# A change to a kernel

A Trainium2 kernel in raw Bass. Each change is traced through the code before it is run; then its result is given, and at the end why.

## The inputs

From the reference program:

~~~python
D_MODEL = 1024
BATCH = 1
SEQ = 512
DEPTH = 1
CONV_WIDTH = 512
CONV_KERNEL = 31
N_HEADS = 8
QK_NOPE_DIM = 64
QK_ROPE_DIM = 32
V_HEAD_DIM = 64
Q_LORA_RANK = 384
KV_LORA_RANK = 256
ROPE_THETA = 10000.0
Q_BLOCK = 128
QK_HEAD_DIM = QK_NOPE_DIM + QK_ROPE_DIM
MLA_WIDTH = N_HEADS * V_HEAD_DIM
D_FF = 2816
FFN_KERNEL = 3
N_BRANCHES = 2
NORM_EPS = 1e-6
IN_SPLITS = (2 * CONV_WIDTH, Q_LORA_RANK, KV_LORA_RANK, QK_ROPE_DIM, N_BRANCHES * D_MODEL)
D_IN = 2 * CONV_WIDTH + Q_LORA_RANK + KV_LORA_RANK + QK_ROPE_DIM + N_BRANCHES * D_MODEL
ATT_HEADS = 8
ATT_HEAD_DIM = 128
KV_LATENT = 256
IDX_HEADS = 8
IDX_DIM = 64
TOPK_MAX = 256
ATT_SCALE = ATT_HEAD_DIM ** -0.5
INDEX_SCALE = (IDX_HEADS ** -0.5) * (IDX_DIM ** -0.5)
DN_HEADS = 8
DN_DK = 128
DN_DV = 128
CONV_WIDTH_2 = 4
CHUNK = 64
N_GROUPS = 4
EXPERTS_PER_GROUP = 8
N_EXPERTS = N_GROUPS * EXPERTS_PER_GROUP
EXPERT_TOPK = 2
EXPERT_FF = 512
MOE_BLOCK = 128
LN_EPS = 1e-5
RMS_EPS = 1e-6
N_IN = sum(COL_SIZES)
def setup_inputs(seed=0):
    out = dict(first_inputs(seed))
    for name, value in second_inputs(seed + 1).items():
        if name != "x":
            out[name + "_2"] = value
    return out
def setup_inputs(seed=0):
    import zlib
    import numpy as np
    out = dict(_drawn_inputs(seed))
    spreads = {}
    factors = {'norm1_g': 4.662,
     'conv_dw_b': 3.056,
     'conv_ln_g': 4.217,
     'conv_ln_b': 4.872,
     'b_conv_out': 3.364,
     'q_norm_g': 8.0,
     'kv_norm_g': 8.0,
     'norm2_g': 3.224,
     'ffn_dw_b': 3.06,
     'b_ada_2': 3.941,
     'kv_norm_g_2': 8.0,
     'dn_norm_g_2': 26.552}
    for name, (base, spread) in spreads.items():
        noise = np.random.default_rng([zlib.crc32(name.encode()), seed]).standard_normal(out[name].shape)
        drawn = base * np.exp(spread * noise) if base else spread * noise
        out[name] = jnp.asarray(drawn.astype(out[name].dtype))
    for name, factor in factors.items():
        out[name] = (out[name] * factor).astype(out[name].dtype)
    return out
~~~

## The kernel

This version passes the check below. Parts that the changes do not touch are left out, as marked.

~~~python
from contextlib import ExitStack
import numpy as np
import concourse.bass as bass
from concourse import mybir
ACT = mybir.ActivationFunctionType
ALU = mybir.AluOpType
AX = mybir.AxisListType
F32 = mybir.dt.float32
I32 = mybir.dt.int32
U32 = mybir.dt.uint32
P = 128
S = 512
# ... lines 13 to 15 left out
CW, CK = 512, 31
CT = CW // P
HPAD = CK // 2
# ... lines 19 to 21 left out
FT = FF // P
# ... lines 23 to 43 left out
    def job(self, name, i, engine, blocks=None, shared=None):
# ... lines 45 to 69 left out
def plan_first(p):
# ... lines 71 to 73 left out
    for t in range(CT):
        p.job("cgate", t, "act", column_blocks("w_in", D, span(CW + t * P)))
        p.job("cval", t, "dve", column_blocks("w_in", D, span(t * P)))
# ... lines 77 to 167 left out
VECS = {}
def vec_layout():
    at = 0
    for name, n in (("norm1_g", 8), ("conv_dw_w", CT * CK), ("conv_dw_b", CT), ("conv_ln_g", CT),
                    ("conv_ln_b", CT), ("b_conv_out", 8), ("q_norm_g", 3), ("kv_norm_g", 2),
# ... lines 173 to 176 left out
        VECS[name] = (at, n)
# ... lines 178 to 180 left out
def vec_array(inputs):
    out = np.zeros((P, NVEC), np.float32)
    def put(name, a):
        at, n = VECS[name]
# ... lines 185 to 187 left out
    for name, n in (("norm1_g", 8), ("conv_dw_b", CT), ("conv_ln_g", CT), ("conv_ln_b", CT),
# ... lines 189 to 192 left out
    put("conv_dw_w", inputs["conv_dw_w"][0].reshape(CK, CT, P).transpose(2, 1, 0).reshape(P, -1))
# ... lines 194 to 205 left out
class Core:
    def __init__(self, nc, ctx, plan, args):
# ... lines 208 to 214 left out
        self.vecs = self.sb("vecs", [P, NVEC])
# ... lines 216 to 230 left out
    def sem(self, name):
        if name not in self.sems:
            self.sems[name] = self.ctx.enter_context(self.nc.semaphore(name))
        return self.sems[name]
    def vec(self, name, i=0):
        at = VECS[name][0] + i
        return self.vecs[:, at:at + 1]
    def view(self, at, *shape):
        n = int(np.prod(shape))
        assert at + n <= ARENA, (at, n)
        v = self.arena[:, at:at + n]
        if len(shape) == 2:
            return v.rearrange("p (a b) -> p a b", a=shape[0])
        if len(shape) == 3:
            return v.rearrange("p (a b c) -> p a b c", a=shape[0], b=shape[1])
        return v
# ... lines 247 to 254 left out
    def put_away(self, name, i):
        who, value = self.plan.emptied[name, i]
        return self.sem("emptied_" + who), value
# ... lines 258 to 268 left out
X_, H_, BIG_ = 0, 4096, 8192
U_ = BIG_ + FT * S
CV_ = U_ + CT * (S + CK - 1)
C_ = CV_ + CT * S
# ... lines 273 to 276 left out
O_ = TMP_ + 6 * S
# ... lines 278 to 283 left out
def first_pe(c, pe):
    x, h = c.view(X_, DT, S), c.view(H_, DT, S)
    qn, kvn = c.view(C_, 3, S), c.view(C_ + 3 * S, 2, S)
    qT, kT, v = c.view(BIG_, H1, S), c.view(BIG_ + 4096, H1, S), c.view(BIG_ + 8192, TT, S)
# ... lines 288 to 290 left out
    cv, mg, act = c.view(CV_, CT, S), c.view(BIG_, DT, S), c.view(BIG_, FT, S)
# ... lines 292 to 295 left out
            pe.wait_ge(*c.bank_free(name, i))
        bank, at = c.bank(name, i), c.plan.first[name, i]
        for k in range(tiles):
            if k == 0 or (at + k) % CHUNK == 0:
                pe.wait_ge(*c.landed(at + k))
            if ready:
                pe.wait_ge(c.sem(ready), k + 1)
            m = pe.matmul(bank, c.weight(at + k), rhs(k), start=k == 0, stop=k == tiles - 1)
        m.then_inc(c.sem("job_done"), 1)
    def column_sum(name, k, tiles):
        if k == 0 and c.reused(name, 0):
            pe.wait_ge(*c.bank_free(name, 0))
        squares[0] += 1
        pe.wait_ge(c.sem("squares"), squares[0])
        m = pe.matmul(c.bank(name, 0), c.ones[:, :], sq[:, k % 4, :], start=k == 0, stop=k == tiles - 1)
        m.then_inc(c.sem("job_done") if k == tiles - 1 else sq_used, 1)
    def column_sums(name, tiles):
        for k in range(tiles):
            column_sum(name, k, tiles)
    pe.wait_ge(c.sem("constants"), 2)
    column_sums("ss1", DT)
    pe.wait_ge(c.sem("h1"), DT)
    for t in range(CT):
        gemm("cgate", t, lambda k: h[:, k, :], DT)
        gemm("cval", t, lambda k: h[:, k, :], DT)
    for t in range(3):
        gemm("qc", t, lambda k: h[:, k, :], DT)
    for t in range(2):
        gemm("kvc", t, lambda k: h[:, k, :], DT)
    column_sums("ssq", 3)
    gemm("kr", 0, lambda k: h[:, k, :], DT)
    column_sums("sskv", 2)
    for i in range(H1):
        gemm("uq", i, lambda k: qn[:, k, :], 3, ready=None if i else "qn")
    pe.wait_ge(c.sem("kvn"), 2)
    for i in range(H1 // 2):
        gemm("uk", i, lambda k: kvn[:, k, :], 2)
    for t in range(TT):
        pe.wait_ge(*c.bank_free("v", t))
        bank = c.bank("v", t)
        pe.wait_ge(*c.landed(c.plan.first["v", t]))
        for k in range(2):
            m = pe.matmul(bank, kvn[:, k, t * P:(t + 1) * P],
                          c.weight(c.plan.first["v", t] + 4 * k, 4), start=k == 0, stop=k == 1)
        m.then_inc(c.sem("job_done"), 1)
    n = H1 * TT
    pe.wait_ge(c.sem("kr_spread"), H1)
    pe.wait_ge(*c.put_away("v", TT - 1))
    for i in range(n + 2):
        if i < n:
            hd, t = i // TT, i % TT
            pe.wait_ge(*c.bank_free("sc", i))
            bank = c.bank("sc", i)
            pe.wait_ge(*c.put_away("uq", hd))
            pe.wait_ge(*c.put_away("uk", hd // 2))
            pe.matmul(bank, qT[0:96, hd, t * P:(t + 1) * P], kT[0:96, hd, :], start=True, stop=True) \
                .then_inc(c.sem("job_done"), 1)
        if 1 <= i <= n:
            pe.wait_ge(*c.bank_free("pt", i - 1))
            bank = c.bank("pt", i - 1)
            pe.wait_ge(*c.put_away("sc", i - 1))
            for k in range(TT):
                m = pe.transpose(bank[:, k * P:(k + 1) * P], prob[:, (i - 1) % 2, k * P:(k + 1) * P], c.ident[:, :])
            m.then_inc(c.sem("job_done"), 1)
        if i >= 2:
            j = i - 2
            hd = j // TT
            pe.wait_ge(*c.bank_free("pv", j))
            bank = c.bank("pv", j)
            pe.wait_ge(*c.put_away("pt", j))
            for k in range(TT):
                m = pe.matmul(bank[:, 0:VD], probT[:, j % 2, k, :], v[:, k, hd * VD:(hd + 1) * VD],
                              start=k == 0, stop=k == TT - 1)
            m.then_inc(c.sem("job_done"), 1)
    for t in range(TT):
        pe.wait_ge(*c.bank_free("ot", t))
        bank = c.bank("ot", t)
        pe.wait_ge(*c.put_away("pv", n - TT + t))
        for j in range(TT):
            m = pe.transpose(bank[:, j * P:(j + 1) * P], o[:, t, j * P:(j + 1) * P], c.ident[:, :])
# ... lines 376 to 382 stand in the diff
    for t in range(DT):
        gemm("g1", t, lambda k: h[:, k, :], DT)
        if t == 0:
            column_sums("cvar", CT)
        gemm("g2", t, lambda k: h[:, k, :], DT)
        gemm("co", t, lambda k: cv[:, k, :], CT, ready=None if t else "cn")
        pe.wait_ge(*c.put_away("ot", TT - 1))
        gemm("mo", t, lambda k: oT[:, k, :], TT)
    pe.wait_ge(*c.put_away("mo", DT - 1))
    for t in range(DT):
        gemm("wo", t, lambda k: mg[:, k, :], DT)
        if t >= 2:
            column_sum("ss2", t - 2, DT)
    for k in (DT - 2, DT - 1):
        column_sum("ss2", k, DT)
    for t in range(FT):
        gemm("fg", t, lambda k: h[:, k, :], DT, ready=None if t else "h2")
        gemm("fu", t, lambda k: h[:, k, :], DT)
    pe.wait_ge(c.sem("act"), FT)
    for t in range(DT):
        gemm("fd", t, lambda k: act[:, k, :], FT)
        if t >= 2:
            column_sum("ssf", t - 2, DT)
    for k in (DT - 2, DT - 1):
        column_sum("ssf", k, DT)
def first_act(c, a):
    x, h = c.view(X_, DT, S), c.view(H_, DT, S)
    qc, kvc, kr = c.view(C_, 3, S), c.view(C_ + 3 * S, 2, S), c.view(C_ + 5 * S, S)
    qT, kT, v = c.view(BIG_, H1, S), c.view(BIG_ + 4096, H1, S), c.view(BIG_ + 8192, TT, S)
    sq, tmp, rstd = c.view(SQ_, 4, S), c.view(TMP_, 6, S), c.view(RS_, S)
    prob, probT = c.view(TMP_, 2, S), c.view(TMP_ + 2 * S, 2, S)
    o, oT, cv = c.view(O_, TT, S), c.view(C_, TT, S), c.view(CV_, CT, S)
    nmax, rsum = c.view(SM_, 4), c.view(SM_ + 4, 4)
    eps = c.cons[:, 0:1]
    used = [0]
    def squares(source, tiles, before=lambda k: None, tables=False):
        for k in range(tiles):
            if tables and k == tiles - 1:
                a.activation(nmax[:, 3:4], eps, ACT.Sqrt)
            before(k)
            if k >= 4:
                used[0] += 1
                a.wait_ge(c.sem("squares_used"), used[0])
            a.activation(sq[:, k % 4, :], source(k), ACT.Square).then_inc(c.sem("squares"), 1)
        used[0] += tiles - 1 - max(tiles - 4, 0)
    def root(name, width, out=None):
        a.wait_ge(*c.finished(name, 0))
        bank = c.bank(name, 0)
        a.activation(rstd if out is None else out, bank, ACT.Sqrt, bias=eps, scale=1.0 / width) \
            .then_inc(c.emptied("act", name, 0), 1)
    a.wait_ge(c.sem("vectors"), 16)
    a.wait_ge(c.sem("constants"), 2)
    for k in range(2):
        a.wait_ge(c.sem(f"x{k}"), 16)
    squares(lambda k: x[:, k, :], DT)
    a.wait_ge(c.sem("angle"), 1)
    a.activation(c.view(TAB_, S)[64:P], c.view(TAB_, S)[64:P], ACT.Sin).then_inc(c.sem("table"), 1)
    root("ss1", D)
    for t in range(CT):
        a.wait_ge(*c.finished("cgate", t))
        bank = c.bank("cgate", t)
        if t >= 2:
            a.wait_ge(*c.put_away("cval", t - 2))
        a.activation(tmp[:, t % 2, :], bank, ACT.Sigmoid).then_inc(c.emptied("act", "cgate", t), 1)
    for t in range(3):
        a.wait_ge(*c.finished("qc", t))
        bank = c.bank("qc", t)
        a.activation(sq[:, t, :], bank, ACT.Square).then_inc(c.sem("squares"), 1)
        a.activation(qc[:, t, :], bank, ACT.Copy).then_inc(c.emptied("act", "qc", t), 1)
    used[0] += 2
    a.wait_ge(c.sem("h1"), DT)
    for t in range(2):
        a.wait_ge(*c.finished("kvc", t))
        bank = c.bank("kvc", t)
        a.activation(kvc[:, t, :], bank, ACT.Copy).then_inc(c.emptied("act", "kvc", t), 1)
    root("ssq", QR)
    a.drain()
    for t in range(2):
        a.activation(sq[:, t, :], kvc[:, t, :], ACT.Square).then_inc(c.sem("squares"), 1)
    used[0] += 1
# ... lines 463 to 505 left out
    squares(lambda k: cv[:, k, :], CT, lambda k: a.wait_ge(c.sem("centred"), k + 1))
# ... lines 507 to 510 left out
    for k in range(CT):
        a.wait_ge(c.sem("scaled"), k + 1)
        a.activation(cv[:, k, :], cv[:, k, :], ACT.Silu, bias=c.vec("conv_ln_b", k), scale=c.vec("conv_ln_g", k)) \
            .then_inc(c.sem("cn"), 1)
    for t in range(DT):
        if t:
            a.wait_ge(*c.finished("g1", t))
            bank = c.bank("g1", t)
            if t >= 2:
                a.wait_ge(*c.put_away("co", t - 2))
            a.activation(tmp[:, t % 2, :], bank, ACT.Sigmoid).then_inc(c.emptied("act", "g1", t), 1)
        a.wait_ge(*c.finished("g2", t))
        bank = c.bank("g2", t)
        if t >= 2:
            a.wait_ge(*c.put_away("mo", t - 2))
        a.activation(tmp[:, 2 + t % 2, :], bank, ACT.Sigmoid).then_inc(c.emptied("act", "g2", t), 1)
    modulation_act(c, a)
    squares(lambda k: x[:, k, :], DT, lambda k: a.wait_ge(*c.put_away("wo", k)), True)
    a.wait_ge(c.sem("scaled"), CT)
    root("ss2", D)
    for t in range(FT):
        for j, name in enumerate(("fg", "fu")):
            f = t + j * FT
            a.wait_ge(*c.finished(name, t))
            bank = c.bank(name, t)
            if t >= 2:
                a.wait_ge(c.sem("act"), t - 1)
            w = VECS["ffn_dw_w"][0] + 3 * f
            a.activation(tmp[:, 2 * (t % 2) + j, :], bank, ACT.Identity, bias=c.vec("ffn_dw_b", f),
                         scale=c.vecs[:, w + 1:w + 2]).then_inc(c.sem("middle_tap"), 1)
        a.wait_ge(*c.put_away("fg", t))
        a.activation(tmp[:, 2 * (t % 2), :], tmp[:, 2 * (t % 2), :], ACT.Silu).then_inc(c.sem("gate_silu"), 1)
    squares(lambda k: x[:, k, :], DT, lambda k: a.wait_ge(*c.put_away("fd", k)), True)
    a.wait_ge(c.sem("h2"), DT)
    root("ssf", D)
def first_dve(c, v):
    x, h = c.view(X_, DT, S), c.view(H_, DT, S)
    qc, kvc, kr = c.view(C_, 3, S), c.view(C_ + 3 * S, 2, S), c.view(C_ + 5 * S, S)
    qT = c.view(BIG_, H1, S)
    u, cv = c.view(U_, CT, S + CK - 1), c.view(CV_, CT, S)
    tmp, rstd, tab = c.view(TMP_, 6, S), c.view(RS_, S), c.view(TAB_, S)
    rstd_kv = c.view(TMP_ + 2 * S, S)
    probT, o = c.view(TMP_ + 2 * S, 2, S), c.view(O_, TT, S)
    mg, act = c.view(BIG_, DT, S), c.view(BIG_, FT, S)
    nmax, rsum, rinv = c.view(SM_, 4), c.view(SM_ + 4, 4), c.view(SM_ + 8, 4)
    def rows_times_root(out, source, gain, tiles, name, root):
        for k in range(tiles):
            v.scalar_tensor_tensor(out[:, k, :], source[:, k, :], c.vec(gain, k), root, ALU.mult, ALU.mult) \
                .then_inc(c.sem(name), 1)
    v.wait_ge(c.sem("vectors"), 16)
    v.wait_ge(c.sem("positions"), 16)
    ang, turns = tmp[64:P, 0, :], tmp[64:P, 1, :]
    v.tensor_copy(turns, c.view(TMP_ + 2 * S, S)[64:P].bitcast(I32))
    v.drain()
    v.tensor_scalar(ang, turns, c.vec("freq")[64:P], None, ALU.mult)
    v.drain()
    v.tensor_scalar(turns, ang, 1.0 / TWO_PI, c.vec("turn")[64:P], ALU.mult, ALU.add)
    v.drain()
    v.tensor_scalar(turns, turns, 12582912.0, None, ALU.add)
    v.drain()
    v.tensor_scalar(turns, turns, -12582912.0, None, ALU.add)
    v.drain()
    for part in (6.28125, 0.0019340515136718750, 1.2556138e-6):
        v.scalar_tensor_tensor(ang, turns, -part, ang, ALU.mult, ALU.add)
        v.drain()
    v.tensor_scalar(ang, ang, c.vec("phase")[64:P], float(np.float32(3.1415925)), ALU.add, ALU.min)
    v.drain()
    v.tensor_scalar(tab[64:P], ang, -float(np.float32(3.1415925)), None, ALU.max).then_inc(c.sem("angle"), 1)
    v.wait_ge(c.sem("x0"), 16)
    v.wait_ge(c.sem("x1"), 16)
    v.wait_ge(*c.put_away("ss1", 0))
    v.reciprocal(rstd, rstd)
    v.drain()
    rows_times_root(h, x, "norm1_g", DT, "h1", rstd)
    v.wait_ge(c.sem("pads"), 1)
    for t in range(CT):
        v.wait_ge(*c.finished("cval", t))
        bank = c.bank("cval", t)
        v.wait_ge(*c.put_away("cgate", t))
        v.tensor_tensor(u[:, t, HPAD:HPAD + S], bank, tmp[:, t % 2, :], ALU.mult) \
            .then_inc(c.emptied("dve", "cval", t), 1)
# ... lines 592 to 598 stand in the diff
                    v.tensor_scalar(cv[:, t, :], u[:, t, 0:S], w, c.vec("conv_dw_b", t), ALU.mult, ALU.add)
                else:
                    m = v.scalar_tensor_tensor(cv[:, t, :], u[:, t, j:j + S], w, cv[:, t, :], ALU.mult, ALU.add)
                    if j == CK - 1:
                        m.then_inc(c.sem("conv"), 1)
            v.drain()
            yield
    taps = conv_taps()
    def rotate(bank, out, scale):
        v.scalar_tensor_tensor(out[64:96], bank[64:96], scale, tab[64:96], ALU.mult, ALU.mult)
        m = v.scalar_tensor_tensor(tmp[64:96, 5, :], bank[96:P], scale, tab[96:P], ALU.mult, ALU.mult)
        return m
    for _ in range(12):
        next(taps)
    v.wait_ge(c.sem("table"), 1)
    v.wait_ge(*c.put_away("ssq", 0))
    v.reciprocal(rstd, rstd)
    v.drain()
    rows_times_root(qc, qc, "q_norm_g", 3, "qn", rstd)
    v.wait_ge(*c.finished("kr", 0))
    bank = c.bank("kr", 0)
    rotate(bank, kr, 1.0).then_inc(c.emptied("dve", "kr", 0), 1)
    v.drain()
    v.tensor_tensor(kr[64:96], kr[64:96], tmp[64:96, 5, :], ALU.add).then_inc(c.sem("kr_turned"), 1)
    v.wait_ge(*c.put_away("sskv", 0))
    v.reciprocal(rstd_kv, rstd_kv)
    v.drain()
    rows_times_root(kvc, kvc, "kv_norm_g", 2, "kvn", rstd_kv)
    for i in range(H1):
        v.wait_ge(*c.finished("uq", i))
        bank = c.bank("uq", i)
        v.wait_ge(c.sem("q_plain"), i + 1)
        rotate(bank, qT[:, i, :], (NOPE + ROPE) ** -0.5)
        v.drain()
        v.tensor_tensor(qT[64:96, i, :], qT[64:96, i, :], tmp[64:96, 5, :], ALU.add) \
            .then_inc(c.emptied("dve", "uq", i), 1)
        v.drain()
        next(taps)
    n = H1 * TT
    for i in range(n + 2):
        if i < n:
            v.wait_ge(*c.finished("sc", i))
            bank = c.bank("sc", i)
            v.tensor_reduce(nmax[:, i % 4:i % 4 + 1], bank, AX.X, ALU.max, negate=True).then_inc(c.sem("nmax"), 1)
        if 1 <= i <= n and i % 2 == 0:
            j = i - 1
            v.wait_ge(*c.finished("pt", j))
            bank = c.bank("pt", j)
            if j >= 2:
                v.wait_ge(*c.finished("pv", j - 2))
            v.tensor_copy(probT[:, j % 2, :], bank).then_inc(c.emptied("dve", "pt", j), 1)
        if i >= 2:
            j = i - 2
            hd, t = j // TT, j % TT
            v.wait_ge(*c.put_away("sc", j))
            v.reciprocal(rinv[:, j % 4:j % 4 + 1], rsum[:, j % 4:j % 4 + 1])
            v.drain()
            v.wait_ge(*c.finished("pv", j))
            bank = c.bank("pv", j)
            v.tensor_scalar(o[:, t, hd * VD:(hd + 1) * VD], bank[:, 0:VD], rinv[:, j % 4:j % 4 + 1], None, ALU.mult) \
                .then_inc(c.emptied("dve", "pv", j), 1)
        if i % 2 == 0:
            next(taps, None)
    for _ in taps:
        pass
    v.wait_ge(*c.put_away("cmean", 0))
    for k in range(CT):
        v.tensor_tensor(cv[:, k, :], cv[:, k, :], tmp[:, 4, :], ALU.subtract).then_inc(c.sem("centred"), 1)
    v.wait_ge(*c.put_away("cvar", 0))
    v.reciprocal(rstd, rstd)
    v.drain()
    for k in range(CT):
        v.tensor_tensor(cv[:, k, :], cv[:, k, :], rstd, ALU.mult).then_inc(c.sem("scaled"), 1)
    v.wait_ge(*c.put_away("ot", TT - 1))
    for t in range(DT):
        v.wait_ge(*c.finished("co", t))
        bank = c.bank("co", t)
        v.wait_ge(*c.put_away("g1", t))
        v.scalar_tensor_tensor(mg[:, t, :], bank, c.vec("b_conv_out", t), tmp[:, t % 2, :], ALU.add, ALU.mult) \
            .then_inc(c.emptied("dve", "co", t), 1)
        v.wait_ge(*c.finished("mo", t))
        bank = c.bank("mo", t)
        v.wait_ge(*c.put_away("g2", t))
        v.tensor_tensor(tmp[:, 4, :], bank, tmp[:, 2 + t % 2, :], ALU.mult)
        v.drain()
        v.tensor_tensor(mg[:, t, :], mg[:, t, :], tmp[:, 4, :], ALU.add).then_inc(c.emptied("dve", "mo", t), 1)
        v.drain()
    for t in range(DT):
        v.wait_ge(*c.finished("wo", t))
        bank = c.bank("wo", t)
        v.tensor_tensor(x[:, t, :], x[:, t, :], bank, ALU.add).then_inc(c.emptied("dve", "wo", t), 1)
    v.wait_ge(*c.put_away("ss2", 0))
    v.reciprocal(rstd, rstd)
    v.drain()
    rows_times_root(h, x, "norm2_g", DT, "h2", rstd)
    ada = modulation(c, v)
    for t in range(FT):
        for j, name in enumerate(("fg", "fu")):
            f = t + j * FT
            w = VECS["ffn_dw_w"][0] + 3 * f
            out = tmp[:, 2 * (t % 2) + j, :]
            v.wait_ge(*c.finished(name, t))
            bank = c.bank(name, t)
            v.wait_ge(c.sem("middle_tap"), 2 * t + j + 1)
            v.scalar_tensor_tensor(out[:, 1:S], bank[:, 0:S - 1], c.vecs[:, w:w + 1], out[:, 1:S], ALU.mult, ALU.add)
            v.drain()
            v.scalar_tensor_tensor(out[:, 0:S - 1], bank[:, 1:S], c.vecs[:, w + 2:w + 3], out[:, 0:S - 1],
                                   ALU.mult, ALU.add).then_inc(c.emptied("dve", name, t), 1)
        v.drain()
        v.wait_ge(c.sem("gate_silu"), t + 1)
        v.tensor_tensor(act[:, t, :], tmp[:, 2 * (t % 2), :], tmp[:, 2 * (t % 2) + 1, :], ALU.mult) \
            .then_inc(c.sem("act"), 1)
        for _ in range(MOD_TILES * (t + 1) // FT - MOD_TILES * t // FT):
            next(ada, None)
    for _ in ada:
        pass
    for t in range(DT):
        v.wait_ge(*c.finished("fd", t))
        bank = c.bank("fd", t)
        v.tensor_tensor(x[:, t, :], x[:, t, :], bank, ALU.add).then_inc(c.emptied("dve", "fd", t), 1)
    v.wait_ge(*c.put_away("ssf", 0))
    v.reciprocal(rstd, rstd)
    v.drain()
    for k in range(DT):
        v.scalar_tensor_tensor(h[:, k, :], x[:, k, :], c.cons[:, 4 + k:5 + k], rstd, ALU.mult, ALU.mult) \
# ... lines 724 to 729 stand in the diff
        g.tensor_copy(kT[64:96, h, :], kr[64:96]).then_inc(c.sem("kr_spread"), 1)
HA, AD = 8, 128
CKV = 256
IH, ID = 8, 64
TOPK = 128
ATT_SCALE = AD ** -0.5
INDEX_SCALE = IH ** -0.5 * ID ** -0.5
DH = 8
NE, NG, EG, EF = 32, 4, 8, 512
SLOTS = 64
OVER = 16
NB = NE + OVER
ALPHA = 2.0 ** 0.25
LN_EPS = 1e-5
SET_ASIDE = -1e30
FUTURE = -1e38
TAKEN = -3e38
C_QA = 0
C_CK = C_QA + HA * AD
C_QI = C_CK + CKV
C_KI = C_QI + IH * ID
C_WI = C_KI + ID
C_DN = C_WI + IH
C_A = C_DN + 3 * D
C_B = C_A + DH
C_Z = C_B + DH
C_G = C_Z + D
DC_ORDER = tuple(range(8, 16)) + tuple(range(8)) + tuple(range(16, 24))
BLK = 32
def decays_at(i):
    return {10: (0, 2), 11: (4, 6), 12: (1, 3), 13: (5, 7)}.get(i, ())
def queries_at(i):
    return {13: (0, 2), 14: (4, 6), 16: (1, 3), 17: (5, 7)}.get(i, ())
def place(b):
    return b // 2 + 4 * (b % 2)
def plan_second(p):
    w = "w_in_2"
    p.job("ki", 0, "act", column_blocks(w, D, ("pair", C_KI, C_KI)))
    for t in range(4):
        p.job("qi", t, "act", column_blocks(w, D, span(C_QI + t * P)))
    p.align(8)
    small = p.weights(column_blocks(w, D, ("small",)))
    for t in range(TT):
        p.job("sm", t, "act", shared=(small, 8))
    for t in range(2):
        p.job("ck", t, "act", column_blocks(w, D, span(C_CK + t * P)))
    p.job("ssck", 0, "act")
    for i in range(3 * IH):
        p.job("is", i, "act")
    for h in range(HA):
        p.job("qa", h, "act", column_blocks(w, D, span(C_QA + h * P)))
    for h in range(HA):
        p.job("kh", h, "act", [("w_uk_2", h * 2 + k, ("head",)) for k in range(2)])
    for f in range(2):
        p.align(8)
        v = p.weights([("w_uv_2", (4 * f + j) * 2 + k, ("head",)) for k in range(2) for j in range(4)])
        for t in range(TT):
            p.job("vh", f * TT + t, "act", shared=(v, 8))
    n = HA * TT
    for i in range(n + 2):
        if i < n:
            p.job("s2", i, "dve")
        if 1 <= i <= n:
            p.job("p2", i - 1, "act")
        if i >= 2:
            p.job("o2", i - 2, "dve")
            if (i - 2) % HA == HA - 1:
                for f in range(2):
                    p.job("y2", (i - 2) // HA * 2 + f, "act")
    for i, t in enumerate(DC_ORDER):
        p.job("dc", t, "dve", column_blocks(w, D, span(C_DN + t * P)))
        if 2 <= i < 18:
            p.job("l2", DC_ORDER[i - 2], "act")
        if i == 3:
            p.job("G", 0, "act")
        for b in decays_at(i):
            p.job("gb", b, "act")
            p.job("kk", b, "dve")
        for b in queries_at(i):
            p.job("qk", b, "dve")
# ... lines 810 to 1158 left out
def second_act(c, a):
# ... lines 1160 to 1166 left out
    sem = c.sem
# ... lines 1168 to 1255 left out
    for i, t in enumerate(DC_ORDER):
        a.wait_ge(*c.finished("dc", t))
        bank = c.bank("dc", t)
        w = VECS["conv_w_2"][0] + 4 * t
        if i >= 16:
            a.wait_ge(c.sem("q_decayed"), i - 15)
        a.activation(qkv[:, t, :], bank, ACT.Copy, scale=c.vecs[:, w + 3:w + 4]).then_inc(sem("last_tap"), 1)
# ... lines 1263 to 1360 left out
def second_dve(c, v):
# ... lines 1362 to 1366 left out
    sm, sem = c.small, c.sem
# ... lines 1368 to 1379 left out
    for k in range(2):
        v.scalar_tensor_tensor(ck[:, k, :], ck[:, k, :], c.vec("kv_norm_g_2", k), rstd, ALU.mult, ALU.mult) \
# ... lines 1382 to 1493 left out
    def block_inverses():
# ... lines 1495 to 1500 left out
        for r in range(BLK - 1):
            n, w = BLK - 1 - r, r + 1
            now = product[:, 0:n * w].rearrange("p (a b) -> p a b", a=n)
            rows = inv[:, r + 1:, 0:w]
            v.tensor_tensor(now, lower[:, r, r + 1:].unsqueeze(2).to_broadcast([P, n, w]),
                            inv[:, r, 0:w].unsqueeze(1).to_broadcast([P, n, w]), ALU.mult)
            v.drain()
            v.tensor_tensor(rows, rows, now, ALU.subtract)
# ... lines 1509 to 1516 left out
    for i, t in enumerate(DC_ORDER):
# ... lines 1518 to 1524 left out
        w = VECS["conv_w_2"][0] + 4 * t
        for s in (1, 2, 3):
            m = v.scalar_tensor_tensor(qkv[:, t, s:S], bank[:, 0:S - s], c.vecs[:, w + 3 - s:w + 4 - s],
# ... lines 1528 to 1625 left out
    for b in range(2 * TT):
# ... lines 1627 to 1629 left out
        v.scalar_tensor_tensor(q[:, g0:g0 + 4, t * P:(t + 1) * P], wide(bank), c.vec("dn_norm_g_2"),
# ... lines 1631 to 1658 left out
    for k in range(DT):
        v.scalar_tensor_tensor(x[:, k, :], x[:, k, :], c.vec("ln_g_2", k), rs, ALU.mult, ALU.mult)
    v.drain()
    for k in range(DT):
        v.tensor_scalar(x[:, k, :], x[:, k, :], c.vec("ln_b_2", k), None, ALU.add)
# ... lines 1664 to 1733 left out
ADA_ = U_
MOD_TILES = 6 * D // P
def modulation(c, v):
# ... lines 1737 to 1745 left out
    v.wait_ge(c.sem("vectors"), 16)
    at, n = VECS["b_ada_2"]
    v.tensor_tensor(c.mod[:, :], c.mod[:, :], c.vecs[:, at:at + n], ALU.add)
# ... lines 1749 to 1752 left out
    at, n = VECS["norm_f_g"]
    v.tensor_tensor(c.cons[:, 4:4 + DT], c.mod[:, 8:16], c.vecs[:, at:at + n], ALU.mult).then_inc(c.sem("mod"), 1)
# ... lines 1755 to 1854 left out
    be = T(RT_BE, OVER + 1)
# ... lines 1856 to 2198 left out
def constants_pool(c, g):
    g.memset(c.cons[:, 0:1], EPS)
    g.memset(c.view(U_, CT * (S + CK - 1)), 0.0).then_inc(c.sem("pads"), 1)
# ... lines 2202 to 2205 left out
def program(nc, plan, args):
    with ExitStack() as ctx:
# ... lines 2208 to 2239 left out
        def _(sp):
# ... lines 2241 to 2243 left out
            sp.dma_start(c.vecs[:, :], args["vecs"]).then_inc(c.sem("vectors"), 16)
# ... lines 2245 to 2253 left out
def kernel(**inputs):
# ... lines 2255 to 2259 left out
    arrays = {
        "xT": inputs["x"][0].T.reshape(DT, P, S).transpose(1, 0, 2),
        "vecs": vec_array(inputs),
# ... lines 2263 to 2282 left out
~~~

## The check

Each version is built for the chip and then run in the instruction-level simulator with its race detector on. The run must end, and the outputs must be finite and agree with the reference within bounds. A version can fail by a data race, a semaphore race, a deadlock, NaN or inf, wrong values, a read of memory that it has not written, or a refusal by the build. The simulator fills memory that was never written with NaN and refuses most reads of bytes that still belong to an earlier tile.

## Change 1, to the kernel above

~~~diff
--- before.py
+++ after.py
@@ -376,7 +376,8 @@
         m.then_inc(c.sem("job_done"), 1)
     pe.wait_ge(*c.bank_free("cmean", 0))
     bank = c.bank("cmean", 0)
-    pe.wait_ge(c.sem("conv"), CT)
+    pe.wait_ge(c.sem("conv"), CT - 1)
+    pe.wait_ge(c.sem("conv_last"), 1)
     for k in range(CT):
         m = pe.matmul(bank, c.ones[:, :], cv[:, k, :], start=k == 0, stop=k == CT - 1)
     m.then_inc(c.sem("job_done"), 1)
@@ -592,7 +593,7 @@
     v.drain()
     def conv_taps():
         for j in range(CK):
-            for t in range(CT):
+            for t in range(CT - 1):
                 w = VECS["conv_dw_w"][0] + t * CK + j
                 w = c.vecs[:, w:w + 1]
                 if j == 0:
@@ -724,6 +725,20 @@
             .then_inc(c.sem("final_scaled"), 1)
     rows_times_root(x, x, "norm_f_g", DT, "block1", rstd)
 def first_pool(c, g):
+    u, cv = c.view(U_, CT, S + CK - 1), c.view(CV_, CT, S)
+    t = CT - 1
+    g.wait_ge(c.sem("vectors"), 16)
+    g.wait_ge(*c.put_away("cval", t))
+    for j in range(CK):
+        w = VECS["conv_dw_w"][0] + t * CK + j
+        w = c.vecs[:, w:w + 1]
+        if j == 0:
+            m = g.tensor_scalar(cv[:, t, :], u[:, t, 0:S], w, c.vec("conv_dw_b", t), ALU.mult, ALU.add)
+        else:
+            m = g.scalar_tensor_tensor(cv[:, t, :], u[:, t, j:j + S], w, cv[:, t, :], ALU.mult, ALU.add)
+        if j < CK - 1:
+            g.drain()
+    m.then_inc(c.sem("conv_last"), 1)
     kT, kr = c.view(BIG_ + 4096, H1, S), c.view(C_ + 5 * S, S)
     g.wait_ge(c.sem("kr_turned"), 1)
     for h in range(H1):
~~~

### Trace

1. Hunks in order.
- `first_pe`, cmean: `wait_ge(conv, CT)` becomes `wait_ge(conv, CT - 1)` plus a new `wait_ge(conv_last, 1)`. The matmuls still read `cv[:, 0..3, :]`.
- `conv_taps` (vector engine): `range(CT)` becomes `range(CT - 1)`, so t = 0, 1, 2. It touches `u`, `cv` and `conv`.
- `first_pool`: a new chain of 31 instructions for t = 3 on `u[:, 3, :]`, `cv[:, 3, :]` and `c.vecs`. It waits on `vectors` and on `put_away("cval", 3)`, drains between taps, and increments `conv_last`. It stands before the `kr_turned` wait.

2. Semaphore counts. CW = 512 and P = 128, so CT = 4.
- In `conv_taps`, `if j == CK - 1: m.then_inc(c.sem("conv"), 1)` runs at j = 30 for t = 0, 1, 2. `conv` ends at 3, and the tensor engine waits for 3.
- `m.then_inc(c.sem("conv_last"), 1)` stands after the Pool loop. There `m` is the j = 30 instruction, so the value goes from 0 to 1 once, against a wait for 1.
- Each semaphore has one incrementing engine, and neither printed wait can be met early by another source.

Does anything else still wait for `conv` to reach 4? The printed lines have only this one wait. Left-out lines, such as those of the DMA queue, cannot be judged.

3. Shapes and taps. S = 512, so a row of `u` has 542 columns.
- At j = 0: `tensor_scalar(cv[:, 3, :], u[:, 3, 0:512], w, bias)`.
- At j = 15: it reads `u[:, 3, 15:527]`, the centred window, since HPAD = 15.
- At j = 30: it reads `u[:, 3, 30:542]`, exactly the row's end.
- The weight column is `VECS["conv_dw_w"][0] + 93 + j`, so 93 to 123 of the 124. That matches `reshape(CK, CT, P).transpose(2, 1, 0)`, which lays columns out as t * 31 + j. The bias is `conv_dw_b` column 3.

The formula and operand order equal those of the vector loop, so tile 3 gets the same convolution.

4. Who writes `u[:, 3]` before Pool reads it?
- `constants_pool` zeroes all of `u` and increments `pads`. The vector engine waits for `pads`, then writes `u[:, t, 15:527]` with an increment of `emptied("dve", "cval", t)`.
- Pool waits on `put_away("cval", 3)`. The plan gives `cval` to `"dve"`, and the same form is used by the scalar engine with t - 2. The wait covers the vector engine's write.
- The pad columns were written by Pool itself before `pads`, and that increment precedes the vector write. So the margins are ordered through `pads` and then `emptied_dve`.
- `c.vecs` is covered by `wait_ge(vectors, 16)`, whose DMA increments by 16.

All bytes read have a completed writer.

5. Dependent taps on Pool. Tap j reads `cv[:, 3, :]`, which tap j - 1 wrote. `if j < CK - 1: g.drain()` places a drain after taps 0 to 29, so one stands between every consecutive pair; none follows tap 30, which carries the semaphore. The Trainium skill's GPSIMD page warns that consecutive Pool instructions are no barrier between cores. Here every access covers the same 128 partitions, so core k reads only partitions 16k to 16k + 15, which it wrote itself. The PSUM page adds that a drain waits for the engine to go idle. The accumulation chain closes through the drains.

6. Is `cv[:, 3]` shared in time with the vector engine? The vector loop now writes only `cv[:, 0..2, :]`, disjoint columns. The first vector access to tile 3 is `v.tensor_tensor(cv[:, k, :], cv[:, k, :], tmp[:, 4, :], ALU.subtract)`, after `wait_ge(put_away("cmean", 0))`. The putting away of cmean needs the bank's finished matmuls, which follow `wait_ge(conv_last, 1)`. So Pool's last write precedes the matmul read, then the bank evacuation, then the subtract. The scalar engine's Square waits on `centred`, later still. The order is transitive through completion semaphores.

7. Later reuse of the `u` columns: `ADA_ = U_`. The printed part of `modulation` is built after the `h2` rows, which follow `ss2`, `wo` and the gated merge. The merge consumes `cn` through `co`, hence cmean and `conv_last`. The DMA or writer that fills `ADA_` is left out. No printed line lets it start before Pool's last read of `u`.

8. Could Pool now block the machine? Previously `first_pool` began with `wait_ge(kr_turned, 1)`. Now the chain comes first and needs only `vectors` and `cval` 3. `cval` 3 needs `pads`, `h1` and `cgate`, none of which depends on `first_pool`. The next Pool work is `kT[64:96, h, :]` with `kr_spread`, and the tensor engine waits for 8 of those before the scores. Pool reaches them after 31 finite instructions. The vector engine reaches `kr_turned` after 12 tap rounds with no wait on `first_pool`. No cycle forms; attention merely starts later.

The generator still yields once per j, 31 times: 12, then 8 in the `uq` loop, then the rest in attention. So `conv` still reaches 3.

9. Legality of the new operands. All are fp32 in SBUF, so the rule that GPSIMD cannot access PSUM is not touched. Both pointer scalars of the `tensor_scalar` are fp32 `[P, 1]`. The skill says elementwise work on GPSIMD is slow, and that its port is shared exclusively with the vector engine, which stalls without changing results. It does not say whether `scalar_tensor_tensor` is accepted on GPSIMD; the printed Pool code uses only `memset` and `tensor_copy`. This remains a build risk with no line supporting a refusal.

10. Weighing. Counts, windows, pads, chain order and downstream readers all close. The riskiest new access is Pool's read of `u[:, 3, :]`, written by the vector engine; `g.wait_ge(*c.put_away("cval", t))` closes it. The output side is closed by `pe.wait_ge(c.sem("conv_last"), 1)`. Residual doubts are instruction support on Pool and any unprinted wait on `conv`. The forecast is a pass.

Verdict before the run: it passes the check (chance of passing: 70 in 100).

### Result

The version was refused by the build.

~~~text
ValueError: I-10578: Engine Pool is invalid for TensorScalarPtr instruction. Must be DVE. A scalar_tensor_tensor runs only on the Vector engine (DVE), and the compiler refuses the program. Use nc.vector.scalar_tensor_tensor
  line 2295, in kernel: program(nc, plan, args)
  line 2244, in program: @block.gpsimd
  line 2247, in _: first_pool(c, pool)
  line 738, in first_pool: m = g.scalar_tensor_tensor(cv[:, t, :], u[:, t, j:j + S], w, cv[:, t, :], ALU.mult, ALU.add)
~~~

## Trying a fix

The message says that `scalar_tensor_tensor` runs only on DVE; the build stops at line 738 in `first_pool`. Step 9 left that support open, and the verdict discounted it. At j = 0 Pool built `g.tensor_scalar`; at j = 1 the change's `g.scalar_tensor_tensor` was refused, and the same line would serve all taps 1 to 30. Pool is to keep tile 3, so each tap needs a product by `tensor_scalar` and a sum by `tensor_tensor`, with a drain between. The product needs its own 512 columns: `cv[:, 3, :]` holds the sum and `u` is needed by later taps. `v` ends at `BIG_` + 10240, so the last row of `act`, from `BIG_` + 10752, is used by no printed line until the feed-forward. No other printed Pool line has this slip.

~~~diff
--- before.py
+++ after.py
@@ -728,4 +728,5 @@
     u, cv = c.view(U_, CT, S + CK - 1), c.view(CV_, CT, S)
     t = CT - 1
+    product = c.view(BIG_ + (FT - 1) * S, S)
     g.wait_ge(c.sem("vectors"), 16)
     g.wait_ge(*c.put_away("cval", t))
@@ -736,5 +737,7 @@
             m = g.tensor_scalar(cv[:, t, :], u[:, t, 0:S], w, c.vec("conv_dw_b", t), ALU.mult, ALU.add)
         else:
-            m = g.scalar_tensor_tensor(cv[:, t, :], u[:, t, j:j + S], w, cv[:, t, :], ALU.mult, ALU.add)
+            g.tensor_scalar(product, u[:, t, j:j + S], w, None, ALU.mult)
+            g.drain()
+            m = g.tensor_tensor(cv[:, t, :], cv[:, t, :], product, ALU.add)
         if j < CK - 1:
             g.drain()
~~~

Pool now issues only `tensor_scalar` and `tensor_tensor`. The drains order each product before its sum, and each sum before the next product overwrites the scratch. `conv_last` still rises once, and `act` is written only after `cmean` has consumed it. New risks are a left-out region sharing the scratch row, and a left-out wait for `conv` to reach 4, which would deadlock. Neither shows in the printed lines, so a pass is likelier than not. Chance of passing: 77 in 100.

The patched version failed with a data race.

~~~text
RaceCondition: Serialization hazard (Pool instruction with Q7 core 4 reading SBUF partitions 64-79 then Pool instruction with Q7 core 0 reading SBUF partitions 64-79): the earlier instruction is Pool instruction #70 and engine Pool is only synchronized with Pool instructions through #69 when the current instruction issues; two Q7 cores both reading, or both writing, the same 16 SBUF partitions at the same time can corrupt data and hang the Pool engine (seen on trn2 hardware). Make the Pool engine wait for the earlier instruction's completion before it issues the current one.
Earlier instruction:
I-10696 :  PL TensorTensor out=[dt.float32@arena_set+23160:[[35000, 128], [1, 512]]] in=[dt.float32@arena_set+23160:[[35000, 128], [1, 512]], dt.float32@arena_set+18944:[[35000, 128], [1, 512]]] op=AluOpType.add  update:S[conv_last]++1
Current instruction:
[cut]
~~~

### A second try, on top of the first

The first fault is gone: the build accepts the product and the sum, and another fault, which the refusal hid, now shows. Pool instruction #70 is the add that raises `conv_last`, tap 30's sum over 128 partitions, in which core 4 reads partitions 64-79. The current instruction is cut. The next printed Pool instruction is the `tensor_copy` of `kr[64:96]`; cores are counted from its start partition, so core 0 reads 64-79. The change's `if j < CK - 1:` leaves no drain after tap 30, hence synchronization only through #69. The `kr_turned` wait follows the vector engine, not that add. Step 5 missed this by comparing taps only among themselves. A drain after the last add must precede the copies; there it covers all eight.

~~~diff
--- before.py
+++ after.py
@@ -743,4 +743,5 @@
             g.drain()
     m.then_inc(c.sem("conv_last"), 1)
+    g.drain()
     kT, kr = c.view(BIG_ + 4096, H1, S), c.view(C_ + 5 * S, S)
     g.wait_ge(c.sem("kr_turned"), 1)
~~~

The drain completes tap 30's add before any `kr` copy issues, so cores 4 and 0 no longer read partitions 64-79 together. The run itself shows that drains count: Pool was synchronized through #69 with only drains between the taps. No semaphore count changes. What remains is a left-out wait for `conv` to reach 4, or a left-out user of the scratch row or of `u`; no printed line shows one. Chance of passing: 83 in 100.

The patched version passed the check.

The pass confirms that Pool accepts the two-step tap, that the final drain ends the reported race, and that no left-out line needs `conv` at 4; the patched version was not run on a chip. The patch cures both faults and keeps tile 3 on Pool. It splits each of taps 1 to 30 into two instructions with a drain between them, needs a scratch row, and lets no `kr` copy issue until the last add is done. That the scratch row is free rests partly on left-out lines, which the run contradicts nowhere.

## Why change 1 failed

The builder's message gives the deciding rule: a fused tap belongs to the Vector engine. In the passing kernel `conv_taps` issued all of them through `v`, which met it.

The second rule comes from the race detector: two Q7 cores must not both read, or both write, the same 16 partitions at once. A Pool instruction that starts at another partition can deal partitions that an earlier one uses to other cores, and then it needs the earlier one's completion. Before the change no tap preceded the copies.

On a chip. The build refuses this version, so no program exists and nothing reaches a chip.

The trace in hindsight. Step 9 went wrong. It checked dtype, memory space and pointer scalars, then called the acceptance of `scalar_tensor_tensor` on GPSIMD "a build risk with no line supporting a refusal". The lack of a stated prohibition was weighed as permission, and step 10 passed it on as a residual doubt. The printed code gave a warning: the other printed calls of it go through `v`, and the Pool calls printed before the change are `memset` and `tensor_copy`. That pattern proves no refusal; the firm rule comes from the message.

Step 5 is right about the taps among themselves, but it stopped at the chain's end. It noted that no drain follows tap 30 and did not set that instruction against the copies of `kr[64:96]`, which start at partition 64. Step 8 named those copies as the next Pool work and asked only whether they could deadlock. Step 10 then called Pool's read of `u[:, 3, :]` the riskiest new access and forecast a pass; the accesses that raced were reads by the last tap and by the next Pool instruction.

The counts of steps 2 and 3 stand, and the doubt about an unprinted wait on `conv` is settled by the pass of the patched version.

To carry over. When a change moves an instruction to another engine, check for each instruction form, not only for its operands and memory, that the new engine accepts it: a fused `scalar_tensor_tensor` is refused on Pool, while `tensor_scalar` and `tensor_tensor` built there in the patched version. On Pool, also check the moved instructions against the Pool instructions before and after them, and order two of them where different start partitions let two cores both read, or both write, the same 16 partitions.
